# A change to a kernel

A Trainium2 kernel in raw Bass. Each change is traced through the code before it is run; then its result is given, and at the end why.

## The inputs

From the reference program:

~~~python
D_MODEL = 1024
BATCH = 1
SEQ = 512
DEPTH = 2
CHUNK = 64
EPS = 1e-6
NEG_INF = -1e30
ATTN_HEADS = 8
ATTN_KV_HEADS = 2
ATTN_GROUP = ATTN_HEADS // ATTN_KV_HEADS
ATTN_HEAD_DIM = 64
ATTN_WIDTH = ATTN_HEADS * ATTN_HEAD_DIM
ATTN_KV_WIDTH = ATTN_KV_HEADS * ATTN_HEAD_DIM
WINDOW = 128
WINDOW_CHUNKS = WINDOW // CHUNK
BAND = WINDOW_CHUNKS * CHUNK
NUM_BUCKETS = 32
MAX_DISTANCE = 128
POOL_WIDTH = D_MODEL // 2
POOL_WINDOWS = (2, 4, 8, 16)
POOL_GROUPS = len(POOL_WINDOWS)
POOL_GROUP_DIM = POOL_WIDTH // POOL_GROUPS
SSM_WIDTH = D_MODEL
SSM_HEAD_DIM = 64
SSM_HEADS = SSM_WIDTH // SSM_HEAD_DIM
SSM_GROUPS = 4
SSM_HEADS_PER_GROUP = SSM_HEADS // SSM_GROUPS
SSM_STATE = 128
SSM_CONV = 4
SSM_CHUNK = CHUNK
SSM_CONV_DIM = SSM_WIDTH + 2 * SSM_GROUPS * SSM_STATE
N_BRANCHES = 3
IN_WIDTH = sum(IN_SPLITS)
kernel_name = "hybrid_gated_streaming_block"
_drawn_inputs = setup_inputs
def setup_inputs(seed: int = 0) -> dict:
    key = jax.random.key(seed)
    ks = jax.random.split(key, 24)
    f32 = jnp.float32
    def nrm(k, shape, sc):
        return jax.random.normal(k, shape, f32) * sc
    dt0 = jnp.exp(jax.random.uniform(ks[12], (DEPTH, SSM_HEADS), f32, float(np.log(1e-3)), float(np.log(1e-1))))
    return {
        'x': nrm(ks[0], (BATCH, SEQ, D_MODEL), 1.0),
        'c': nrm(ks[1], (BATCH, D_MODEL), 1.0),
        'w_ada': nrm(ks[2], (DEPTH, D_MODEL, 3 * D_MODEL), 0.5 * D_MODEL ** -0.5),
        'b_ada': nrm(ks[3], (DEPTH, 3 * D_MODEL), 0.02),
        'norm_w': 1.0 + nrm(ks[4], (DEPTH, D_MODEL), 0.02),
        'w_in': nrm(ks[5], (DEPTH, D_MODEL, IN_WIDTH), D_MODEL ** -0.5),
        'rel_bias': nrm(ks[6], (NUM_BUCKETS, ATTN_HEADS), 0.5),
        'attn_sinks': nrm(ks[7], (DEPTH, ATTN_HEADS), 1.0),
        'pool_w': nrm(ks[8], (DEPTH, POOL_GROUPS, POOL_GROUP_DIM, POOL_GROUP_DIM), POOL_GROUP_DIM ** -0.5),
        'pool_scale': 1.0 + nrm(ks[9], (DEPTH, POOL_WIDTH), 0.1),
        'conv_w': nrm(ks[10], (DEPTH, SSM_CONV, SSM_CONV_DIM), SSM_CONV ** -0.5),
        'conv_b': nrm(ks[11], (DEPTH, SSM_CONV_DIM), 0.02),
        'dt_bias': dt0 + jnp.log(-jnp.expm1(-dt0)),
        'a_log': jnp.log(jax.random.uniform(ks[13], (DEPTH, SSM_HEADS), f32, 1.0, 16.0)),
        'd_skip': 1.0 + nrm(ks[14], (DEPTH, SSM_HEADS), 0.1),
        'ssm_norm_w': 1.0 + nrm(ks[15], (DEPTH, SSM_WIDTH), 0.02),
        'w_pa': nrm(ks[16], (DEPTH, ATTN_WIDTH, D_MODEL), ATTN_WIDTH ** -0.5),
        'w_pb': nrm(ks[17], (DEPTH, POOL_WIDTH, D_MODEL), POOL_WIDTH ** -0.5),
        'w_pc': nrm(ks[18], (DEPTH, SSM_WIDTH, D_MODEL), SSM_WIDTH ** -0.5),
        'w_out': nrm(ks[19], (DEPTH, D_MODEL, D_MODEL), D_MODEL ** -0.5),
        'final_norm_w': 1.0 + nrm(ks[20], (D_MODEL,), 0.02),
    }
def setup_inputs(seed=0):
    import zlib
    import numpy as np
    out = dict(_drawn_inputs(seed))
    spreads = {}
    factors = {'norm_w': 6.944,
     'rel_bias': 4.758,
     'attn_sinks': 8.0,
     'pool_scale': 4.02,
     'conv_b': 64.0,
     'd_skip': 200.0,
     'ssm_norm_w': 192.149,
     'final_norm_w': 27.304,
     'a_log': 2.864}
    for name, (base, spread) in spreads.items():
        noise = np.random.default_rng([zlib.crc32(name.encode()), seed]).standard_normal(out[name].shape)
        drawn = base * np.exp(spread * noise) if base else spread * noise
        out[name] = __import__('jax').numpy.asarray(drawn.astype(out[name].dtype))
    for name, factor in factors.items():
        out[name] = (out[name] * factor).astype(out[name].dtype)
    return out
~~~

## The kernel

This version passes the check below. Parts that the changes do not touch are left out, as marked.

~~~python
from contextlib import ExitStack
import numpy as np
import concourse.bass as bass
from concourse import mybir
F32 = mybir.dt.float32
F32R = mybir.dt.float32r
ALU = mybir.AluOpType
ACT = mybir.ActivationFunctionType
AX_X = mybir.AxisListType.X
ds = bass.ds
P = 128
SEQ, D, DEPTH = 512, 1024, 2
CHUNK = 64
PAIR = 2 * CHUNK
PAIRS = SEQ // PAIR
KT = D // P
# ... lines 17 to 22 left out
PW = D // 2
BT_ = PW // P
SH, SG, SP_, SN = 16, 4, 64, 128
HPG = SH // SG
CONV = 4
CONV_DIM = D + 2 * SG * SN
CT = CONV_DIM // P
# ... lines 30 to 33 left out
U_QKV, U_GA, U_Z, U_XBC, U_MIX, U_B, U_C, U_OUT, COUPLES = 0, 3, 5, 9, 17, 29, 37, 45, 49
MIX = 3
V_BADA, V_NORM, V_PSC, V_CB, V_CW, V_SNW = 0, 24, 32, 36, 52, 116
V_ROWS = 124
# ... lines 38 to 53 left out
        self.eng, self.sem = eng, sem
    def __call__(self):
        self.eng.sem_inc(self.sem, 1)
class Chain:
    def __init__(self, eng, sem, settle):
        self.eng, self.sem, self.settle, self.base, self.n = eng, sem, settle, 0, 0
    def link(self, ins):
        ins.then_inc(self.sem, 1)
        self.n += 1
        self.eng.wait_ge(self.sem, self.base + self.n)
    def loop(self, count, per):
        base, n = self.base, self.n
        self.settle()
        with self.eng.Fori(0, count) as i:
            self.base, self.n = base + n + i * per, 0
            yield i
            assert self.n == per, (self.n, per)
        self.base, self.n = base, n + count * per
def build(nc, x, c, w_ada, b_ada, norm_w, w_in, rel_bias, attn_sinks, pool_w, pool_scale, conv_w, conv_b, dt_bias,
# ... lines 73 to 82 left out
    with ExitStack() as ctx:
        def sb(name, shape, dt=F32):
            return ctx.enter_context(nc.sbuf_tensor(name, shape, dt))
        def sem(name):
            return ctx.enter_context(nc.semaphore(name))
        def sem2(name):
            return [sem(f"{name}{b}") for b in range(2)]
        xT = sb("xT", [P, KT, SEQ])
        h_hi = sb("h_hi", [P, KT, SEQ], F32R)
        h_lo = sb("h_lo", [P, KT, SEQ], F32R)
        y_hi = sb("y_hi", [P, KT, SEQ], F32R)
# ... lines 94 to 106 left out
        tri = sb("tri", [P, CHUNK])
        later = sb("later", [P, P])
        cols = sb("cols", [P, DEPTH, V_ROWS])
        lcol = sb("lcol", [P, V_ROWS + 24 + KT])
        fcol = sb("fcol", [P, 2 * KT])
        mod = sb("mod", [P, DEPTH, 24])
        dtraw = sb("dtraw", [P, KT * SH])
        dtok = sb("dtok", [P, 2, PAIRS, SH])
        decb = sb("decb", [P, 2 * PAIRS, SH])
        sink = sb("sink", [P, DEPTH, HEADS])
        hpar = sb("hpar", [SH, 4, DEPTH])
        dskip = sb("dskip", [P, DEPTH, KT])
        sm = sb("sm", [P, 5, HEADS])
        icnt = sb("icnt", [P, BT_, 16])
        buf_r, buf_d, buf_w, buf_x, buf_s = (tmp[:, 1024 * i:1024 * (i + 1)] for i in range(5))
        buf_b = tmp[:, 5120:5632]
        qkv = big[:, 0:10 * SEQ].rearrange("p (t n) -> p t n", n=SEQ)
        merged = qkv
        csum = big[:, 8 * SEQ:9 * SEQ + 16]
        pgate = big[:, 9 * SEQ + 16:10 * SEQ + 16]
        dg = buf_d[0:SH, 512:512 + 2 * PAIRS * SH].rearrange("p (c h) -> p c h", h=SH)
        gate, pooled = misc[:, 0, :], misc[:, 1, :]
        cvb = misc
        dt_hi = y_hi[:, 0:1, 0:DTW].rearrange("p a n -> p (a n)")
        dt_lo = y_lo[:, 0:1, 0:DTW].rearrange("p a n -> p (a n)")
        k_swap = buf_b
# ... lines 133 to 138 stand in the diff
        psA = ctx.enter_context(nc.psum_tensor("psA", [P, 1024], F32))
        psB = ctx.enter_context(nc.psum_tensor("psB", [P, 1024], F32))
        psC = ctx.enter_context(nc.psum_tensor("psC", [P, 1024], F32))
        psC0, psC1 = psC[:, 0:512], psC[:, 512:1024]
# ... lines 143 to 146 left out
        s_pw, s_bias = sem("poolw_loaded"), sem("bias_loaded")
# ... lines 148 to 158 left out
        s_h32, s_hhi, s_h = sem("h_f32"), sem("h_hi_done"), sem("h_ready")
        s_dtp, s_dtx, s_dte, s_dtu, s_dtl = (sem(n) for n in ("dt_product", "dt_biased", "dt_exp", "dt_one_plus",
                                                              "dt_log"))
        s_acum, s_ea, s_dg = sem("acum_done"), sem("exp_acum"), sem("decay_diag")
        s_dtT, s_dtc = sem("dt_transposed"), sem("dt_tokens")
        s_ksw = sem("k_swapped")
# ... lines 165 to 171 stand in the diff
        s_xdt, s_cbm, s_W, s_xds = sem("xdt"), sem("cb_masked"), sem("cb_decayed"), sem("x_decayed")
        s_E, s_Ec = sem("exp_spread"), sem("exp_spread_copied")
        s_yo, s_st, s_stz, s_stu = sem("y_off"), sem("states"), sem("state_zeroed"), sem("state_updated")
        s_yd, s_yu, s_yz, s_ysq = sem("y_diag"), sem("y_combined"), sem("y_gated"), sem("y_squared")
        s_yn, s_y = sem("y_norm_product"), sem("y_normed")
        s_pm = sem("pool_product")
        s_yb32, s_ybh, s_yb = sem("yb_f32"), sem("yb_hi_done"), sem("yb_ready")
        s_gate = sem("gate_ready")
        s_ych, s_yc = sem("yc_hi_done"), sem("yc_ready")
        s_acc, s_mh, s_m, s_res = sem("merged_f32"), sem("merged_hi_done"), sem("merged_ready"), sem("residual")
# ... lines 182 to 185 left out
        def at(buf, i):
            if isinstance(i, int):
                return buf[:, i]
            return buf[:, ds(i, 1)].rearrange("p a n -> p (a n)")
        def col_at(i):
            return slice(i, i + 1) if isinstance(i, int) else ds(i, 1)
# ... lines 192 to 194 left out
        def heads_of(buf, h, n):
            return buf.rearrange("p (h n) -> p h n", h=h, n=n)
# ... lines 197 to 206 left out
        def _(sp):
# ... lines 208 to 224 left out
            sp.dma_start(icnt[:, :, :], inv_count.unsqueeze(0).broadcast_to([P, BT_, 16])).then_inc(s_small, 16)
# ... lines 226 to 232 left out
            sp.dma_start(band.rearrange("h (q r) -> h q r", r=BANDW),
                         stage_band.unsqueeze(1).broadcast_to([HEADS, CHUNK, BANDW])).then_inc(s_bndw, 16)
            sp.wait_ge(s_bndw, 16)
            def load(l, u, b, w, col, kt=KT):
                sp.wait_ge(s_split[b], (l * COUPLES + u) * 2)
                sp.dma_start(raw[:, b, 0:kt, :],
                             w[ds(l, 1), :, :, ds(col, P)].rearrange("a p k n -> (a p) k n")).then_inc(s_raw[b], 16)
# ... lines 240 to 243 left out
            with sp.Fori(0, DEPTH) as l:
# ... lines 245 to 258 left out
                sp.dma_start(poolw[:, :, :], pool_w_t[ds(l, 1)].rearrange("a p g n -> (a p) g n")).then_inc(s_pw, 16)
# ... lines 260 to 277 left out
        def _(pool):
            carry = Carrier(pool, s_gwait)
# ... lines 280 to 299 left out
            def split(l, u, b, kt=KT):
                for k in range(0, kt, BT_):
                    if k == 0:
                        pool.wait_ge(s_hi[b], l * COUPLES + u + 1)
                    nc.gpsimd.tensor_tensor(w_lo[:, b, k:k + BT_, :], raw[:, b, k:k + BT_, :],
                                            w_hi[:, b, k:k + BT_, :].bitcast(F32), ALU.subtract
                                            ).then_inc(s_split[b], 2 * BT_ // kt)
# ... lines 307 to 310 left out
            with pool.Fori(0, DEPTH) as l:
# ... lines 312 to 314 left out
                carry()
                nc.gpsimd.tensor_copy(dt_hi[:, 0:KT * SH], dtraw[:, :]).then_inc(s_dth, 1)
                pool.wait_ge(s_dth, l + 1)
                nc.gpsimd.tensor_tensor(dt_lo[:, 0:KT * SH], dtraw[:, :], dt_hi[:, 0:KT * SH].bitcast(F32),
                                        ALU.subtract).then_inc(s_dts, 1)
                section(l, 1, U_MIX - 1)
                with pool.Fori(0, PAIRS) as p:
# ... lines 322 to 324 left out
                    for m in range(2):
                        split(l, u + 1 + m, 0)
                        split(l, u + 1 + m, 1, BT_)
                section(l, U_B, KT, BT_)
                section(l, U_C, COUPLES - U_C)
        @block.tensor
        def _(pe):
# ... lines 332 to 348 stand in the diff
                    last = mm(psC0[:, t:t + 1], sum_sq[:, t * P:(t + 1) * P], ones[:, 0:1])
                last.then_inc(s_stat, 1)
            def spread(ps, sems, n):
                pe.wait_ge(sems[3], n)
                for t in range(4):
                    last = mm(ps[:, t * P:(t + 1) * P], q_inv[:, t:t + 1].broadcast_to([P, P]), ident[:, :])
# ... lines 355 to 357 left out
            for l in range(DEPTH):
                nc.tensor.transpose(psC0[:, l * P:l * P + V_ROWS], stage_v[0:V_ROWS, l, :],
                                    ident[0:V_ROWS, 0:V_ROWS])
            nc.tensor.transpose(psC0[:, 2 * P:2 * P + 2 * KT], stage_e[0:2 * KT, :],
# ... lines 362 to 364 left out
            for i in range(KT):
                for e in range(2):
                    last = mm(psC1[e * 64:(e + 1) * 64, 256 + 2 * i:258 + 2 * i],
                              ident[0:SH, 2 * i + e:2 * i + e + 1].broadcast_to([SH, 64]), hpar[:, 2, :])
# ... lines 369 to 420 left out
            def seg_sums(l, p):
                pe.wait_ge(s_R, l * PAIRS + p + 1)
                pe.wait_ge(s_yu, l * PAIRS + p)
                for half in range(2):
                    last = mm(psA[:, half * 512:(half + 1) * 512], later[:, :],
                              buf_r[:, half * 512:(half + 1) * 512])
                last.then_inc(s_diff, 1)
                for i in range(KT):
                    last = nc.tensor.transpose(psB[:, i * P:(i + 1) * P], xbc[:, i, p * PAIR:(p + 1) * PAIR],
                                               ident[:, :])
                last.then_inc(s_xtr, 1)
                pe.wait_ge(s_yb32, l * PAIRS + p)
                pe.wait_ge(s_y, l * PAIRS + p)
                for g in range(SG):
                    for par in range(2):
                        tok = slice((2 * p + par) * CHUNK, (2 * p + par + 1) * CHUNK)
                        mm(psC0[par * 64:(par + 1) * 64, g * 64:(g + 1) * 64], xbc[:, KT + g, tok],
                           xbc[:, KT + SG + g, tok])
                for g in range(SG):
                    last = nc.tensor.transpose(psC1[:, g * P:(g + 1) * P],
                                               xbc[:, KT + g, p * PAIR:(p + 1) * PAIR], ident[:, :])
                last.then_inc(s_cb, 1)
# ... lines 443 to 458 left out
            def states(l, p, par):
# ... lines 460 to 467 left out
                last.then_inc(s_st, 1)
            def y_diag(l, p):
                pe.wait_ge(s_Ec, l * PAIRS + p + 1)
                pe.wait_ge(s_W, l * PAIRS + p + 1)
                carry()
                for h in range(SH):
                    for par in range(2):
# ... lines 475 to 477 left out
                        last = mm(psA[e * 64:(e + 1) * 64, c0:c0 + 64],
                                  buf_x[rows, h * 64:(h + 1) * 64], buf_w[rows, h * 64:(h + 1) * 64])
                last.then_inc(s_yd, 1)
            def pool_mm(l, p):
                pe.wait_ge(s_evac[0], l * COUPLES + U_MIX + p * MIX + 1)
                pe.wait_ge(s_stu, (l * PAIRS + p + 1) * 2)
                mm(psC0, poolw[:, p, :], pooled).then_inc(s_pm, 1)
            def norm_mm(l, p):
                pe.wait_ge(s_ysq, l * PAIRS + p + 1)
                for g in range(SG):
                    for t in range(2):
                        last = mm(psC1[:, g:g + 1], buf_x[:, (2 * g + t) * P:(2 * g + t + 1) * P], ones[:, 0:1],
# ... lines 490 to 497 stand in the diff
                    cut = slice(k * SH, k * SH + P)
                    mm(psC0, dt_hi[:, cut], h_hi[:, k, :], k == 0, False)
                    mm(psC0, dt_hi[:, cut], h_lo[:, k, :], False, False)
                    last = mm(psC0, dt_lo[:, cut], h_hi[:, k, :], False, k == KT - 1)
                last.then_inc(s_dtp, 1)
                with pe.Fori(1, U_XBC) as u:
                    h_tile(l, u, 0)
                    h_tile(l, u, 1)
                for b in range(2):
                    pe.wait_ge(s_evac[b], l * COUPLES + U_XBC)
                for t in range(PAIRS):
                    last = nc.tensor.transpose(psC1[:, t * P:(t + 1) * P], qkv[:, 5, t * P:(t + 1) * P], ident[:, :])
                last.then_inc(s_vT, 1)
                pe.wait_ge(s_dg, l + 1)
                carry()
                for t in range(PAIRS):
                    nc.tensor.transpose(psC0[:, t * SH:(t + 1) * SH], buf_d[0:SH, t * P:(t + 1) * P],
                                        ident[0:SH, 0:SH])
                    nc.tensor.transpose(psC0[:, (PAIRS + t) * SH:(PAIRS + t + 1) * SH],
                                        buf_w[0:SH, 512 + t * P:512 + (t + 1) * P], ident[0:SH, 0:SH])
                mm(psC0[:, P:2 * P], ones[0:SH, :], buf_d[0:SH, 512:512 + 2 * PAIRS * SH]).then_inc(s_dtT, 1)
                pe.wait_ge(s_ksw, (l + 1) * 32)
                pe.wait_ge(s_yu, l * PAIRS)
                carry()
                for p in range(PAIRS):
                    u = U_XBC + 2 * p
# ... lines 524 to 552 stand in the diff
                    norm_mm(l, p)
                    tile(l, u + 2, 1, y_hi, y_lo, 0, BT_)
                    spread(psC1, grp, l * PAIRS + p + 1)
                pe.wait_ge(s_yb, (l + 1) * PAIRS)
                carry()
                with pe.Fori(U_B, U_C) as u:
                    h_tile(l, u, 0)
                    tile(l, u, 1, y_hi, y_lo, BT_, BT_)
                with pe.Fori(U_C, U_OUT) as u:
# ... lines 562 to 570 stand in the diff
                spread(psC0, rms, l + 2)
            pe.wait_ge(s_fn, KT)
            for t in range(PAIRS):
                ps = psA if t % 2 == 0 else psB
# ... lines 575 to 580 left out
        def _(act):
            def f(o, i, func, **kw):
                return nc.scalar.activation(o, i, func, **kw)
            def w_hi_part(l, u, b, kt=KT):
                act.wait_ge(s_tile[b], l * COUPLES + u)
                act.wait_ge(s_raw[b], (l * COUPLES + u) * 16 + 16)
                f(w_hi[:, b, 0:kt, :], raw[:, b, 0:kt, :], ACT.Copy).then_inc(s_hi[b], 1)
            def squares(j, base, l=None, updated=None):
                for b in range(2):
                    if l is not None:
# ... lines 591 to 594 left out
                    f(misc[:, b, :], at(xT, j * 2 + b), ACT.Square, scale=D ** -0.5).then_inc(s_sq, 1)
# ... lines 596 to 601 left out
            f(fcol[:, 0:KT], psC0[:, 2 * P:2 * P + KT], ACT.Silu).then_inc(s_cact, 1)
            act.wait_ge(s_small, 16 * N_SMALL)
            f(hpar[:, 3, :], hpar[:, 1, :], ACT.Exp).then_inc(s_ea0, 1)
            for t in range(PAIRS):
                ps = psA if t % 2 == 0 else psB
                act.wait_ge(s_xT, t + 1)
                f(xT[:, :, t * P:(t + 1) * P], ps[:, :].rearrange("p (k n) -> p k n", n=P), ACT.Copy).then_inc(s_xc, 1)
            act.wait_ge(s_xc, PAIRS)
            with act.Fori(0, KT // 2) as j:
                squares(j, 0)
            seed(rms, 1)
            act.wait_ge(s_bndw, 16)
# ... lines 614 to 623 stand in the diff
                    f(dst, main[b][:, :], func).then_inc(s_evac[b], 1)
                for b in range(2):
                    evac(0, b, qkv[:, b], ACT.Copy)
                act.wait_ge(s_dtx, l + 1)
                f(buf_d[0:SH, 512:1024], buf_d[0:SH, 0:512], ACT.Abs).then_inc(s_act, 1)
                act.wait_ge(s_act, l + 1)
                f(buf_w[0:SH, 0:512], buf_d[0:SH, 512:1024], ACT.Exp, scale=-1.0).then_inc(s_dte, 1)
                for b in range(2):
                    evac(1, b, qkv[:, 2 + b], ACT.Copy)
                act.wait_ge(s_dtu, l + 1)
                f(buf_r[0:SH, 0:512], buf_w[0:SH, 512:1024], ACT.Ln).then_inc(s_dtl, 1)
                for b in range(2):
                    evac(2, b, qkv[:, 4 + b], ACT.Copy)
                act.wait_ge(s_evac[0], l * COUPLES + 3)
                for e in range(2):
                    act.dma_start(k_swap[e * 64:(e + 1) * 64, :],
                                  qkv[(1 - e) * 64:(2 - e) * 64, 4, :]).then_inc(s_ksw, 16)
                act.wait_ge(s_acum, l + 1)
                f(ea[:, :], buf_r[0:SH, 512:1024], ACT.Exp).then_inc(s_ea, 1)
# ... lines 643 to 645 left out
                def evac_z(j, b):
                    act.wait_ge(s_tile[b], l * COUPLES + j + (U_Z + 1))
                    f(at(zs, j * 2 + b), main[b][:, :], ACT.Silu).then_inc(s_evac[b], 1)
# ... lines 649 to 655 left out
                with act.Fori(0, PAIRS) as p:
                    def first_tap(i):
                        b = i % 2
                        if i < 3:
                            w_hi_part(l, p * 2 + (U_XBC + i // 2 + 1), b)
                        act.wait_ge(s_xbc, l * CT + p * 4 + max(i - 1, 0))
                        act.wait_ge(s_tile[b], l * COUPLES + p * 2 + (U_XBC + i // 2 + 1))
                        f(cvb[:, b, :], main[b][:, :], ACT.Identity, bias=lcol[:, ds(p * 4 + (V_CB + i), 1)],
                          scale=lcol[:, ds(p * 4 + (V_CW + (CONV - 1) * CT + i), 1)]).then_inc(s_cv, 1)
                    def conv_silu(i):
                        b = i % 2
                        act.wait_ge(s_evac[b], l * COUPLES + p * 2 + (U_XBC + i // 2 + 1))
                        f(at(xbc, p * 4 + i), cvb[:, b, :], ACT.Silu).then_inc(s_xbc, 1)
                    w_hi_part(l, p * 2 + U_XBC, 1)
                    act.wait_ge(s_nm, l * PAIRS + p + 1)
                    for h in range(HEADS):
                        f(buf_d[:, h * P:(h + 1) * P], buf_r[:, h * P:(h + 1) * P], ACT.Exp,
                          bias=sm[:, 1, h:h + 1], accum_out=sm[:, 2, h:h + 1])
                    f(sm[:, 3, :], sm[:, 3, :], ACT.Exp).then_inc(s_ex, 1)
# ... lines 675 to 687 stand in the diff
                with act.Fori(0, PAIRS) as p:
                    u = p * MIX + U_MIX
                    def sigmoid(m):
                        w_hi_part(l, u + (2 + m), 0)
                        act.wait_ge(s_tile[0], l * COUPLES + u + (2 + m))
                        act.wait_ge(s_evac[1], l * COUPLES + u + (1 + m))
                        f(gate, main[0][:, :], ACT.Sigmoid).then_inc(s_evac[0], 1)
                    w_hi_part(l, u, 1)
                    act.wait_ge(s_diff, l * PAIRS + p + 1)
# ... lines 697 to 700 left out
                    f(buf_b, psC1, ACT.Copy).then_inc(s_btk, 1)
                    w_hi_part(l, u + 1, 0)
                    act.wait_ge(s_E, l * PAIRS + p + 1)
                    act.wait_ge(s_xds, l * PAIRS + p + 1)
                    f(buf_d, psA[:, :], ACT.Copy).then_inc(s_Ec, 1)
                    evac(u, 1, pgate, ACT.Silu, BT_)
# ... lines 707 to 711 left out
                    act.wait_ge(s_yb32, l * PAIRS + p + 1)
                    f(at(y_hi, p + BT_), buf_b, ACT.Copy).then_inc(s_ybh, 1)
                    seed(grp, l * PAIRS + p + 1)
                    sigmoid(1)
                def gate_tile(u, kt):
                    w_hi_part(l, u, 1, kt)
                    w_hi_part(l, u + 1, 0)
                    act.wait_ge(s_tile[0], l * COUPLES + u + 1)
                    act.wait_ge(s_evac[1], l * COUPLES + u)
                    f(gate, main[0][:, :], ACT.Sigmoid).then_inc(s_evac[0], 1)
                def yc_hi(k):
                    f(at(y_hi, k), at(xbc, k), ACT.Copy, scale=lcol[:, ds(k + V_SNW, 1)]).then_inc(s_ych, 1)
                act.wait_ge(s_y, (l + 1) * PAIRS)
                with act.Fori(0, BT_) as m:
                    gate_tile(m + U_B, BT_)
                    yc_hi(m)
                with act.Fori(BT_, KT) as m:
                    gate_tile(m + U_B, BT_)
                act.wait_ge(s_tile[1], l * COUPLES + U_C)
                with act.Fori(BT_, KT) as k:
# ... lines 732 to 741 stand in the diff
                seed(rms, l + 2)
            for t in range(PAIRS):
                ps = psA if t % 2 == 0 else psB
                act.wait_ge(s_fT, t + 1)
                f(stage_x[:, t, :], ps[:, :], ACT.Copy).then_inc(s_fc, 1)
# ... lines 747 to 750 left out
        def _(dve):
            ch = Chain(dve, s_dve, Carrier(dve, s_dwait))
            tt, ts_, stt = nc.vector.tensor_tensor, nc.vector.tensor_scalar, nc.vector.scalar_tensor_tensor
            def add_squares(j, b, base):
                dve.wait_ge(s_sq, base + j * 2 + (b + 1))
                tt(sum_sq, sum_sq, misc[:, b, :], ALU.add).then_inc(s_sum, 1)
                dve.wait_ge(s_sum, base + j * 2 + (b + 1))
            def inverse_root(sems, summed, n, ps):
                dve.wait_ge(summed, n)
                ts_(q_mean, ps[:, 0:4], EPS, None, ALU.add).then_inc(sems[0], 1)
# ... lines 761 to 764 left out
                tt(q_inv, q_inv, q_tmp, ALU.mult).then_inc(sems[3], 1)
# ... lines 766 to 768 left out
            nc.vector.tensor_copy(fcol[:, KT:2 * KT], psC0[:, 2 * P + KT:2 * P + 2 * KT]).then_inc(s_cols, 1)
# ... lines 770 to 776 left out
            ts_(hpar[:, 3, :], hpar[:, 3, :], -1.0, None, ALU.mult)
            ch.link(nc.vector.memset(sum_sq, 0.0))
            for j in ch.loop(KT // 2, 0):
                for b in range(2):
                    add_squares(j, b, 0)
            inverse_root(rms, s_stat, 1, psC0)
            dve.wait_ge(s_cact, 1)
            dve.wait_ge(s_cols, 2)
            for l in ch.loop(DEPTH, 2):
                dve.wait_ge(s_adam, l)
                ch.link(nc.vector.memset(ada_acc, 0.0))
                for j in ch.loop(KT // 2, 0):
                    for b in range(2):
                        dve.wait_ge(s_ada[b], (l * (KT // 2) + j) * 16 + 16)
                        stt(ada_acc, slab[b], fcol[:, ds(j * 2 + b, 1)], ada_acc, ALU.mult, ALU.add
                            ).then_inc(s_adau[b], 1)
                        dve.wait_ge(s_adau[b], l * (KT // 2) + j + 1)
                dve.wait_ge(s_adam, l + 1)
                ch.link(tt(at(mod, l), psA[:, 0:24], at(cols, l)[:, V_BADA:V_BADA + 24], ALU.add))
# ... lines 796 to 818 stand in the diff
                dve.wait_ge(s_dtp, l + 1)
                ts_(v, psC0[0:SH, :], hpar[:, 0, ds(l, 1)], None, ALU.add).then_inc(s_dtx, 1)
                dve.wait_ge(s_dte, l + 1)
                ts_(u_, e_, 1.0, None, ALU.add).then_inc(s_dtu, 1)
                dve.wait_ge(s_dtu, l + 1)
                ch.link(stt(d2, u_, -1.0, e_, ALU.add, ALU.subtract))
                ch.link(nc.vector.reciprocal(e_, u_))
                ch.link(tt(d2, d2, e_, ALU.mult))
                dve.wait_ge(s_dtl, l + 1)
                ch.link(tt(ln, ln, d2, ALU.subtract))
                ch.link(stt(v, v, 0.0, ln, ALU.max, ALU.add))
                ts_(u_, v, hpar[:, 3, ds(l, 1)], None, ALU.mult)
                ch.link(nc.vector.memset(e_[:, 0:CHUNK], 0.0))
                for c_ in range(2 * PAIRS):
                    cut = slice(c_ * CHUNK, (c_ + 1) * CHUNK)
                    last = nc.vector.tensor_tensor_scan(out=acum[:, cut], data0=u_[:, cut], data1=e_[:, 0:CHUNK],
                                                        initial=0.0, op0=ALU.add, op1=ALU.add)
# ... lines 836 to 838 left out
                tt(dg, ident[0:SH, 0:SH].unsqueeze(1).broadcast_to([SH, 2 * PAIRS, SH]),
                   chunk_end.unsqueeze(2).broadcast_to([SH, 2 * PAIRS, SH]), ALU.mult).then_inc(s_dg, 1)
# ... lines 841 to 847 left out
                nc.vector.tensor_copy(dtok[:, :, :, :].rearrange("p w t h -> p (w t h)"), psC0[:, 0:P])
                nc.vector.tensor_copy(decb[:, :, :].rearrange("p c h -> p (c h)"), psC0[:, P:2 * P]
                                      ).then_inc(s_dtc, 1)
                for b in range(2):
                    dve.wait_ge(s_evac[b], l * COUPLES + U_Z)
                def conv_taps(p, i):
                    b = i % 2
                    dve.wait_ge(s_cv, l * CT + p * 4 + (i + 1))
                    for tap in range(CONV - 2, -1, -1):
                        back = CONV - 1 - tap
                        ins = stt(cvb[:, b, back:SEQ], main[b][:, 0:SEQ - back],
                                  lcol[:, col_at(p * 4 + (V_CW + tap * CT + i))], cvb[:, b, back:SEQ],
                                  ALU.mult, ALU.add)
                        if tap:
                            ch.link(ins)
                        else:
                            ins.then_inc(s_evac[b], 1)
                def attention(p):
                    dve.wait_ge(s_sc, l * PAIRS + p + 1)
                    ch.link(stt(buf_r, psA[:, :], ATT_SCALE, buf_s, ALU.mult, ALU.add))
                    if isinstance(p, int):
                        ch.link(nc.vector.memset(heads_of(buf_r[0:CHUNK, :], HEADS, P)[:, :, CHUNK:P], NEG_INF))
                    ch.link(nc.vector.tensor_reduce(out=sm[:, 0, :], in_=heads_of(buf_r, HEADS, P), axis=AX_X,
                                                    op=ALU.max))
                    ch.link(tt(sm[:, 0, :], sm[:, 0, :], at(sink, l), ALU.max))
                    ts_(sm[:, 1, :], sm[:, 0, :], -1.0, None, ALU.mult)
                    tt(sm[:, 3, :], at(sink, l), sm[:, 0, :], ALU.subtract).then_inc(s_nm, 1)
                    conv_taps(p, 0)
                    dve.wait_ge(s_ex, l * PAIRS + p + 1)
                    ch.link(tt(sm[:, 4, :], sm[:, 2, :], sm[:, 3, :], ALU.add))
                    ch.link(nc.vector.reciprocal(sm[:, 4, :], sm[:, 4, :]))
# ... lines 879 to 920 stand in the diff
                    cbm = pooled[:, 0:SG * 64]
                    tt(heads_of(cbm, SG, 64), heads_of(psC0[:, 0:SG * 64], SG, 64),
                       tri[:, :].unsqueeze(1).broadcast_to([P, SG, 64]), ALU.mult).then_inc(s_cbm, 1)
# ... lines 924 to 926 left out
                    for g in range(SG):
                        cut = slice(g * 256, (g + 1) * 256)
                        last = stt(heads_of(buf_w[:, cut], HPG, 64), heads_of(buf_d[:, cut], HPG, 64), 1.0,
                                   cbm[:, g * 64:(g + 1) * 64].unsqueeze(1).broadcast_to([P, HPG, 64]), ALU.min,
# ... lines 931 to 936 stand in the diff
                    ch.link(nc.vector.tensor_tensor_scan(out=csum[:, 16:16 + SEQ], data0=main[0][:, :],
                                                         data1=csum[:, 0:1].broadcast_to([P, SEQ]), initial=0.0,
                                                         op0=ALU.add, op1=ALU.add))
                    ch.settle()
# ... lines 941 to 947 stand in the diff
                        dve.wait_ge(s_st, l * 2 * PAIRS + p * 2 + (par + 1))
# ... lines 949 to 954 stand in the diff
                    dve.wait_ge(s_yd, l * PAIRS + p + 1)
                    y_d = buf_d.rearrange("p (i a q) -> p i a q", a=2, q=64)
                    ch.link(tt(y_d, y_d, psA[:, :].rearrange("p (a i q) -> p i a q", a=2, q=64), ALU.add))
                    for i in range(KT):
                        last = stt(xbc[:, i, tok], xbc[:, i, tok], gskip[:, i:i + 1], buf_d[:, i * P:(i + 1) * P],
                                   ALU.mult, ALU.add)
                    last.then_inc(s_yu, 1)
                    merge_a(0)
                    dve.wait_ge(s_yu, l * PAIRS + p + 1)
# ... lines 964 to 970 stand in the diff
                    merge_a(1)
                    dve.wait_ge(grp[4], l * PAIRS + p + 1)
# ... lines 973 to 978 stand in the diff
                    dve.wait_ge(s_acc, n)
                    dve.wait_ge(s_tile[1], l * COUPLES + u + 1)
                    dve.wait_ge(s_evac[0], l * COUPLES + u + 1)
                    tt(buf_r[:, 0:512], main[1][:, :], gate, ALU.mult).then_inc(s_evac[1], 1)
                    dve.wait_ge(s_evac[1], l * COUPLES + u + 1)
                    tt(at(merged, m), at(merged, m), buf_r[:, 0:512], ALU.add).then_inc(s_acc, 1)
                def yc_lo(k):
                    dve.wait_ge(s_ych, l * KT + k + 1)
                    stt(at(y_lo, k), at(xbc, k), lcol[:, ds(k + V_SNW, 1)], at(y_hi, k).bitcast(F32), ALU.mult,
                        ALU.subtract).then_inc(s_yc, 1)
                def merged_lo(k):
                    dve.wait_ge(s_mh, l * KT + k + 1)
                    tt(at(h_lo, k), at(merged, k), at(h_hi, k).bitcast(F32), ALU.subtract).then_inc(s_m, 1)
                with dve.Fori(0, BT_) as m:
                    merge(0, m)
                    yc_lo(m)
                with dve.Fori(BT_, KT) as m:
                    merge(0, m)
                with dve.Fori(BT_, KT) as k:
# ... lines 998 to 1006 left out
                with dve.Fori(0, KT // 2) as j:
                    for b in range(2):
                        dve.wait_ge(s_tile[b], l * COUPLES + j + (U_OUT + 1))
# ... lines 1010 to 1014 left out
            dve.wait_ge(rms[4], DEPTH + 1)
# ... lines 1016 to 1037 left out
~~~

## The check

Each version is built for the chip and then run in the instruction-level simulator with its race detector on. The run must end, and the outputs must be finite and agree with the reference within bounds. A version can fail by a data race, a semaphore race, a deadlock, NaN or inf, wrong values, a read of memory that it has not written, or a refusal by the build. The simulator fills memory that was never written with NaN and refuses most reads of bytes that still belong to an earlier tile.

## Change 1, to the kernel above

~~~diff
--- before.py
+++ after.py
@@ -133,6 +133,7 @@
         v_tok = buf_x[:, 0:512].rearrange("p (t n) -> p t n", n=P)
         v_mix = buf_x[:, 512:1024].rearrange("p (t n) -> p t n", n=P)
         gmod = lcol[:, V_ROWS:V_ROWS + 24]
+        h_tmp = [t[:, i * 512:(i + 1) * 512] for t in (buf_w, buf_r) for i in range(2)]
         sum_sq = buf_x[:, 0:512]
         gskip = lcol[:, V_ROWS + 24:V_ROWS + 24 + KT]
         main = [ctx.enter_context(nc.psum_tensor(f"main{b}", [P, SEQ], F32)) for b in range(2)]
@@ -165,7 +166,7 @@
         s_vT, s_vx = sem("v_transposed"), sem("v_tokens")
         s_sc, s_nm, s_ex, s_pr = sem("scores"), sem("neg_max"), sem("probs_exp"), sem("probs_normed")
         s_pT, s_pTc, s_pv = sem("probs_transposed"), sem("probsT_copied"), sem("pv_product")
-        s_yt, s_yth, s_ya = sem("ya_f32"), sem("ya_hi_done"), sem("ya_ready")
+        s_ya = sem("ya_ready")
         s_cv, s_xbc = sem("conv_first_tap"), sem("xbc_ready")
         s_R, s_diff, s_dec = sem("seg_rhs"), sem("seg_sums"), sem("decay")
         s_xtr, s_cb, s_btk = sem("x_tokens"), sem("cb_product"), sem("b_tokens")
@@ -332,17 +333,19 @@
             carry = Carrier(pe, s_pwait)
             def mm(o, a, b_, start=True, stop=True):
                 return nc.tensor.matmul(o, a, b_, start=start, stop=stop)
-            def tile(l, u, b, rhs_hi, rhs_lo, k0=0, kt=KT):
+            def tile(l, u, b, rhs_hi, rhs_lo, k0=0, kt=KT, ready=None):
                 pe.wait_ge(s_evac[b], l * COUPLES + u)
                 for k in range(kt):
                     if k % BT_ == 0:
                         pe.wait_ge(s_split[b], (l * COUPLES + u) * 2 + (k + BT_) * 2 // kt)
+                    if ready is not None:
+                        pe.wait_ge(ready, l * KT + k + 1)
                     mm(main[b][:, :], w_hi[:, b, k, :], rhs_hi[:, k0 + k, :], k == 0, False)
                     mm(main[b][:, :], w_hi[:, b, k, :], rhs_lo[:, k0 + k, :], False, False)
                     last = mm(main[b][:, :], w_lo[:, b, k, :], rhs_hi[:, k0 + k, :], False, k == kt - 1)
                 last.then_inc(s_tile[b], 1)
-            def h_tile(l, u, b):
-                tile(l, u, b, h_hi, h_lo)
+            def h_tile(l, u, b, ready=None):
+                tile(l, u, b, h_hi, h_lo, ready=ready)
             def sum_squares(n):
                 pe.wait_ge(s_sum, n)
                 for t in range(PAIRS):
@@ -490,8 +493,7 @@
                                   t == 0, t == 1)
                 last.then_inc(s_yn, 1)
             with pe.Fori(0, DEPTH) as l:
-                pe.wait_ge(s_h, (l + 1) * KT)
-                h_tile(l, 0, 0)
+                h_tile(l, 0, 0, s_h)
                 h_tile(l, 0, 1)
                 pe.wait_ge(s_dts, l + 1)
                 for k in range(KT):
@@ -524,29 +526,36 @@
                     scores(l, p)
                     h_tile(l, u, 0)
                     h_tile(l, u, 1)
+                    h_tile(l, u + 1, 0)
                     probs_t(l, p)
-                    h_tile(l, u + 1, 0)
+                    h_tile(l, u + 1, 1)
                     if p == 0:
                         pe.wait_ge(s_dtc, l + 1)
                         pe.wait_ge(s_vx, l + 1)
                     pv(l, p)
-                    h_tile(l, u + 1, 1)
-                pe.wait_ge(s_xbc, (l + 1) * CT)
-                pe.wait_ge(s_stz, l + 1)
-                pe.wait_ge(s_ya, (l + 1) * PAIRS)
-                pe.wait_ge(s_pw, (l + 1) * 16)
                 for p in range(PAIRS):
                     u = U_MIX + MIX * p
-                    seg_sums(l, p)
-                    h_tile(l, u, 0)
+                    if p == 0:
+                        h_tile(l, u, 0)
+                        pe.wait_ge(s_xbc, (l + 1) * CT)
+                        seg_sums(l, p)
+                        h_tile(l, u, 1)
+                        pe.wait_ge(s_stz, l + 1)
+                    else:
+                        seg_sums(l, p)
+                        h_tile(l, u, 0)
                     exp_spread(l, p)
                     y_off(l, p, 0)
                     states(l, p, 0)
-                    h_tile(l, u, 1)
+                    h_tile(l, *((u + 1, 0) if p == 0 else (u, 1)))
                     y_off(l, p, 1)
                     states(l, p, 1)
-                    h_tile(l, u + 1, 0)
+                    if p > 0:
+                        h_tile(l, u + 1, 0)
                     y_diag(l, p)
+                    if p == 0:
+                        pe.wait_ge(s_ya, (l + 1) * PAIRS)
+                        pe.wait_ge(s_pw, (l + 1) * 16)
                     tile(l, u + 1, 1, y_hi, y_lo, 0, BT_)
                     pool_mm(l, p)
                     h_tile(l, u + 2, 0)
@@ -562,9 +571,9 @@
                     h_tile(l, u, 0)
                     pe.wait_ge(s_yc, (l + 1) * KT)
                     tile(l, u, 1, y_hi, y_lo)
-                pe.wait_ge(s_m, (l + 1) * KT)
-                carry()
-                with pe.Fori(U_OUT, COUPLES) as u:
+                h_tile(l, U_OUT, 0, s_m)
+                h_tile(l, U_OUT, 1)
+                with pe.Fori(U_OUT + 1, COUPLES) as u:
                     h_tile(l, u, 0)
                     h_tile(l, u, 1)
                 sum_squares((l + 2) * KT)
@@ -614,10 +623,10 @@
             with act.Fori(0, DEPTH) as l:
                 for b in range(2):
                     w_hi_part(l, 0, b)
-                with act.Fori(0, KT // 2) as j:
-                    for b in range(2):
-                        act.wait_ge(s_h32, l * KT + j * 2 + b + 1)
-                        f(at(h_hi, j * 2 + b), buf_w[:, b * 512:(b + 1) * 512], ACT.Copy).then_inc(s_hhi, 1)
+                with act.Fori(0, KT // 4) as j:
+                    for b in range(4):
+                        act.wait_ge(s_h32, l * KT + j * 4 + b + 1)
+                        f(at(h_hi, j * 4 + b), h_tmp[b], ACT.Identity, bias=gmod[:, ds(j * 4 + b, 1)]).then_inc(s_hhi, 1)
                 def evac(u, b, dst, func, kt=KT):
                     w_hi_part(l, u + 1, b, kt)
                     act.wait_ge(s_tile[b], l * COUPLES + u + 1)
@@ -675,13 +684,10 @@
                     first_tap(0)
                     first_tap(1)
                     conv_silu(0)
+                    first_tap(2)
+                    conv_silu(1)
                     act.wait_ge(s_pT, l * PAIRS + p + 1)
                     f(buf_w, psB[:, :], ACT.Copy).then_inc(s_pTc, 1)
-                    first_tap(2)
-                    conv_silu(1)
-                    act.wait_ge(s_yt, l * PAIRS + p + 1)
-                    f(y_hi[:, 0:BT_, ds(p * PAIR, PAIR)], buf_r[:, 0:512].rearrange("p (i n) -> p i n", n=PAIR),
-                      ACT.Copy).then_inc(s_yth, 1)
                     first_tap(3)
                     conv_silu(2)
                     conv_silu(3)
@@ -732,10 +738,13 @@
                     yc_hi(k)
                 with act.Fori(0, KT) as m:
                     gate_tile(m + U_C, KT)
-                w_hi_part(l, U_OUT, 1)
-                with act.Fori(0, KT) as k:
+                def merged_hi(k):
                     act.wait_ge(s_acc, l * 2 * KT + k + (KT + 1))
                     f(at(h_hi, k), at(merged, k), ACT.Copy).then_inc(s_mh, 1)
+                with act.Fori(0, KT - 1) as k:
+                    merged_hi(k)
+                w_hi_part(l, U_OUT, 1)
+                merged_hi(KT - 1)
                 with act.Fori(0, KT // 2 - 1) as j:
                     squares(j, (l + 1) * KT, l, l * COUPLES + j + (U_OUT + 1))
                 squares(KT // 2 - 1, (l + 1) * KT, None, (l + 1) * COUPLES)
@@ -796,23 +805,20 @@
                 gain = at(mod, l)[:, KT:2 * KT]
                 stt(gain, gain, 1.0, at(cols, l)[:, V_NORM:V_NORM + KT], ALU.add, ALU.mult).then_inc(s_mod, 1)
             dve.wait_ge(s_mod, DEPTH)
-            for l in ch.loop(DEPTH, 111):
+            for l in ch.loop(DEPTH, 115):
                 nc.vector.tensor_copy(lcol[:, 0:V_ROWS], at(cols, l))
                 nc.vector.tensor_copy(gmod, at(mod, l))
                 nc.vector.tensor_copy(gskip, at(dskip, l))
                 dve.wait_ge(rms[4], l + 1)
-                for j in ch.loop(KT // 2, 1):
-                    t = [buf_w[:, b * 512:(b + 1) * 512] for b in range(2)]
-                    dve.wait_ge(s_h, l * KT + j * 2)
-                    tt(t[0], at(xT, j * 2), psC0, ALU.mult)
-                    ch.link(tt(t[1], at(xT, j * 2 + 1), psC0, ALU.mult))
-                    for b in range(2):
-                        ts_(t[b], t[b], gmod[:, ds(j * 2 + (KT + b), 1)], gmod[:, ds(j * 2 + b, 1)], ALU.mult,
-                            ALU.add).then_inc(s_h32, 1)
-                    for b in range(2):
-                        dve.wait_ge(s_hhi, l * KT + j * 2 + (b + 1))
-                        tt(at(h_lo, j * 2 + b), t[b], at(h_hi, j * 2 + b).bitcast(F32), ALU.subtract
-                           ).then_inc(s_h, 1)
+                for j in ch.loop(KT // 4, 0):
+                    dve.wait_ge(s_h, l * KT + j * 4)
+                    for b in range(4):
+                        stt(h_tmp[b], at(xT, j * 4 + b), gmod[:, ds(j * 4 + (KT + b), 1)], psC0, ALU.mult,
+                            ALU.mult).then_inc(s_h32, 1)
+                    for b in range(4):
+                        dve.wait_ge(s_hhi, l * KT + j * 4 + (b + 1))
+                        stt(at(h_lo, j * 4 + b), h_tmp[b], gmod[:, ds(j * 4 + b, 1)],
+                            at(h_hi, j * 4 + b).bitcast(F32), ALU.add, ALU.subtract).then_inc(s_h, 1)
                 v, d2 = buf_d[0:SH, 0:512], buf_d[0:SH, 512:1024]
                 e_, u_ = buf_w[0:SH, 0:512], buf_w[0:SH, 512:1024]
                 ln, acum = buf_r[0:SH, 0:512], buf_r[0:SH, 512:1024]
@@ -879,42 +885,43 @@
                     probs = heads_of(buf_d, HEADS, P)
                     tt(probs, probs, sm[:, 4, :].unsqueeze(2).broadcast_to([P, HEADS, P]), ALU.mult
                        ).then_inc(s_pr, 1)
-                    conv_taps(p, 1)
-                    conv_taps(p, 2)
+                    for i in range(1, 4):
+                        conv_taps(p, i)
                     dve.wait_ge(s_pv, l * PAIRS + p + 1)
                     tok = tok_at(p)
-                    tt(buf_r[:, 0:512].rearrange("p (i a q) -> p i a q", i=BT_, a=2),
-                       psC0.rearrange("p (a i q) -> p i a q", a=2, i=BT_),
-                       qkv[:, 6:10, tok].rearrange("p i (a q) -> p i a q", a=2), ALU.mult).then_inc(s_yt, 1)
-                    dve.wait_ge(s_yth, l * PAIRS + p + 1)
+                    ch.link(tt(buf_r[:, 0:512].rearrange("p (i a q) -> p i a q", i=BT_, a=2),
+                               psC0.rearrange("p (a i q) -> p i a q", a=2, i=BT_),
+                               qkv[:, 6:10, tok].rearrange("p i (a q) -> p i a q", a=2), ALU.mult))
+                    ch.link(nc.vector.tensor_copy(y_hi[:, 0:BT_, tok], heads_of(buf_r[:, 0:512], BT_, PAIR)))
                     tt(y_lo[:, 0:BT_, tok], heads_of(buf_r[:, 0:512], BT_, PAIR), y_hi[:, 0:BT_, tok].bitcast(F32),
                        ALU.subtract).then_inc(s_ya, 1)
-                    conv_taps(p, 3)
                 dve.wait_ge(s_bias, (l + 1) * 128)
                 attention(0)
-                for p in ch.loop(PAIRS - 1, 13):
+                for p in ch.loop(PAIRS - 1, 15):
                     attention(p + 1)
+                per_head = [P, SH, 64]
+                def seg_rhs(p):
+                    tt(heads_of(buf_r, SH, 64), at(dtok[:, 1], p).unsqueeze(2).broadcast_to(per_head),
+                       tri[:, :].unsqueeze(1).broadcast_to(per_head), ALU.mult).then_inc(s_R, 1)
+                dve.wait_ge(s_ya, (l + 1) * PAIRS)
+                seg_rhs(0)
                 nc.vector.memset(csum[:, 0:16], 0.0)
                 nc.vector.memset(buf_s, 0.0).then_inc(s_stz, 1)
                 dve.wait_ge(s_stz, l + 1)
                 dve.wait_ge(s_xbc, (l + 1) * CT)
-                for p in ch.loop(PAIRS, 11):
+                def mix(p):
                     u = p * MIX + U_MIX
                     tok = tok_at(p)
-                    per_head = [P, SH, 64]
                     hv = [heads_of(b_, SH, 64) for b_ in (buf_r, buf_d, buf_x, buf_s)]
                     r_h, d_h, x_h, s_h_ = hv
                     def merge_a(m):
                         dve.wait_ge(s_tile[1], l * COUPLES + u + (2 + m))
                         dve.wait_ge(s_evac[0], l * COUPLES + u + (2 + m))
                         tt(at(merged, p * 2 + m), main[1][:, :], gate, ALU.mult).then_inc(s_evac[1], 1)
-                    dve.wait_ge(s_st, l * 2 * PAIRS + p * 2)
-                    tt(r_h, dtok[:, 1, ds(p, 1), :].rearrange("p a h -> p (a h)").unsqueeze(2).broadcast_to(per_head),
-                       tri[:, :].unsqueeze(1).broadcast_to(per_head), ALU.mult).then_inc(s_R, 1)
                     dve.wait_ge(s_xtr, l * PAIRS + p + 1)
                     dve.wait_ge(s_yn, l * PAIRS + p)
                     tt(x_h, heads_of(psB[:, :], SH, 64),
-                       dtok[:, 0, ds(p, 1), :].rearrange("p a h -> p (a h)").unsqueeze(2).broadcast_to(per_head),
+                       at(dtok[:, 0], p).unsqueeze(2).broadcast_to(per_head),
                        ALU.mult).then_inc(s_xdt, 1)
                     dve.wait_ge(s_cb, l * PAIRS + p + 1)
                     dve.wait_ge(s_pm, l * PAIRS + p)
@@ -931,6 +938,7 @@
                                    ALU.mult)
                     last.then_inc(s_W, 1)
                     dve.wait_ge(s_xdt, l * PAIRS + p + 1)
+                    dve.wait_ge(s_diff, l * PAIRS + p + 1)
                     tt(r_h, x_h, d_h[:, :, CHUNK - 1].unsqueeze(2).broadcast_to(per_head), ALU.mult
                        ).then_inc(s_xds, 1)
                     dve.wait_ge(s_tile[0], l * COUPLES + u + 1)
@@ -941,7 +949,7 @@
                     ch.link(tt(pooled, csum[:, 16:16 + SEQ], csum[:, ds(16 - (2 << p), SEQ)], ALU.subtract))
                     few = sm[:, 0:2, :].rearrange("p a h -> p (a h)")
                     ch.link(tt(few, pooled[:, 0:16], at(icnt, p), ALU.mult))
-                    ch.link(stt(pooled, pooled, icnt[:, ds(p, 1), 15:16].rearrange("p a b -> p (a b)"),
+                    ch.link(stt(pooled, pooled, at(icnt, p)[:, 15:16],
                                 main[0][:, :], ALU.mult, ALU.subtract))
                     tt(pooled[:, 0:16], few, main[0][:, 0:16], ALU.subtract).then_inc(s_evac[0], 1)
                     for par in range(2):
@@ -949,6 +957,8 @@
                         ch.link(tt(s_h_, s_h_, at(decb, p * 2 + par).unsqueeze(2).broadcast_to(per_head), ALU.mult))
                         tt(buf_s, buf_s, psC[:, :], ALU.add).then_inc(s_stu, 1)
                         dve.wait_ge(s_stu, l * 2 * PAIRS + p * 2 + (par + 1))
+                    if not isinstance(p, int):
+                        seg_rhs(p + 1)
                     dve.wait_ge(s_yo, l * 2 * PAIRS + p * 2 + 2)
                     dve.wait_ge(s_Ec, l * PAIRS + p + 1)
                     ch.link(tt(buf_d, buf_d, psB[:, :], ALU.mult))
@@ -964,7 +974,7 @@
                     tt(xbc[:, 0:KT, tok], xbc[:, 0:KT, tok], zs[:, :, tok], ALU.mult).then_inc(s_yz, 1)
                     dve.wait_ge(s_pm, l * PAIRS + p + 1)
                     dve.wait_ge(s_evac[1], l * COUPLES + u + 1)
-                    stt(buf_b, psC0, lcol[:, ds(p + V_PSC, 1)], pgate, ALU.mult, ALU.mult).then_inc(s_yb32, 1)
+                    stt(buf_b, psC0, lcol[:, col_at(p + V_PSC)], pgate, ALU.mult, ALU.mult).then_inc(s_yb32, 1)
                     dve.wait_ge(s_ybh, l * PAIRS + p + 1)
                     tt(at(y_lo, p + BT_), buf_b, at(y_hi, p + BT_).bitcast(F32), ALU.subtract).then_inc(s_yb, 1)
                     inverse_root(grp, s_yn, l * PAIRS + p + 1, psC1)
@@ -973,6 +983,9 @@
                     y_p = xbc[:, 0:KT, tok].rearrange("p (g t) n -> p g t n", t=2)
                     tt(y_p, y_p, heads_of(psC1, SG, P).unsqueeze(2).broadcast_to([P, SG, 2, P]), ALU.mult
                        ).then_inc(s_y, 1)
+                for p in ch.loop(PAIRS - 1, 11):
+                    mix(p)
+                mix(PAIRS - 1)
                 def merge(branch, m):
                     u = m + (U_B, U_C)[branch]
                     n = l * 2 * KT + m + branch * KT
~~~

### Trace

1. The hunks, in order.
- `h_tmp`: four 512-column views, two in `buf_w` and two in `buf_r`.
- `s_yt` and `s_yth` go.
- `tile`/`h_tile` gain `ready`, a wait per k. Layer entry uses `s_h`, and `U_OUT` uses `s_m`.
- PE attention: `h_tile(u+1,0)` moves before `probs_t`, and `h_tile(u+1,1)` before `pv`.
- PE mix: p == 0 has its own order, and the waits on `s_xbc`, `s_stz`, `s_ya` and `s_pw` move.
- ACT: h_hi is made in fours with a bias from `gmod`, conv steps are reordered, the y_hi copy is dropped, and `w_hi_part(l, U_OUT, 1)` moves.
- DVE: the h loop is `ch.loop(KT // 4, 0)` with `stt`, y_hi is copied on DVE, `conv_taps(p, 3)` moves up, `seg_rhs` is split out, a wait on `s_diff` is added, the last `mix` is peeled, and 111 becomes 115.

2. Does the chain count agree? The old body has 4*1 from h, 14 from `attention(0)`, 3*13 and 4*11, which is 101, so 10 remain for the dt part and the rest. The new body has 0 + 16 + 3*15 + 3*11 + 11 = 105. Adding 10 gives 115, which matches.

3. Are the `ready` waits right? At l = 0, k = 0 waits for 1 and k = 7 for 8. At l = 1 they run 9 to 16. `s_h` rises once per `h_lo` tile, after `s_hhi` for that tile, so both halves exist. The dt product overwrites psC0 only after `h_tile(l,0,0)` has passed all eight. That closes psC0.

4. Can `merged_hi` overwrite h_hi while PE reads it, now that `w_hi_part(l, U_OUT, 1)` no longer precedes it? The last `gate_tile` waits `s_tile[0] >= l*49 + 45`, which is the end of `h_tile(44, 0)`. The b = 1 tiles of U_C read y_hi and y_lo. ACT has therefore passed the last reader of h. Unit 45 on b = 0 got its weights from that same `gate_tile`, so no cycle appears.

5. Does the attention order deadlock? At p = 0, u = 9, PE `h_tile(10,0)` needs `s_evac[0] >= 10`. That comes from `conv_taps(0,0)`, which needs only `first_tap(0)`. ACT `first_tap(2)` then waits tile[0] >= 11, which that tile gives. `conv_silu(1)` needs `conv_taps(p,1)`, which DVE reaches after `s_pr`. PE `probs_t` needs `s_pr` too. `first_tap(3)` needs tile[1] >= 11, from `h_tile(10,1)`, which needs `conv_taps(p,1)`. DVE reaches `s_pv` after tap 3, and PE's `pv` does not need DVE beyond that. The order goes through; p = 3 ends with unit 17 on b = 0 prepared by `first_tap(2)`.

6. Mix, p = 0: `h_tile(17,0)` runs before the `s_xbc` wait and touches only h and main[0], freed by `conv_taps(3,2)`. `h_tile(18,0)` now follows `states(0)` and needs evac[0] >= 18. DVE gives that before it waits on `s_st`, and ACT issued `w_hi_part(18,0)` before its `s_E` wait. `seg_sums` needs `s_R` = 1, raised after DVE waited `s_ya`, so psC0 has been read. `s_pw` and `s_ya` stand before the y tile and `pool_mm`.

7. `seg_rhs(p + 1)` writes buf_r after `s_st` has reached both halves, so `states` has read it. It runs for loop values 0, 1 and 2, and `seg_rhs(0)` stands before, giving four increments. The write of `r_h` (x decayed) could meet `seg_sums` reading buf_r; the new `s_diff` wait closes it. In the peeled mix, `ds(16 - (2 << 3), SEQ)` starts at 0, and `col_at` covers the integer index.

8. Operands: each new `stt` has one PSUM input at most (psC0). The algebra is xT*gain*inv, then plus shift minus h_hi, with ACT adding the same shift through `bias`. The values agree.

9. What did the removed links order? The old h loop ran two `tt` without `gmod`, the second as `ch.link(tt(t[1], ...))`, then `ts_` reading `gmod`. The link's wait, by in-order completion, also proved `tensor_copy(gmod, at(mod, l))` finished. Now the sequence is `tensor_copy(gmod, ...)`, `tensor_copy(gskip, ...)`, `dve.wait_ge(rms[4], l + 1)`, settle, `dve.wait_ge(s_h, l * KT)`, then `stt(..., gmod[:, ds(j * 4 + (KT + b), 1)], psC0, ...)`. Does any of these wait for the copy? None of the three copies increments anything. `rms[4]` comes from PE's spread, caused by statistics that precede the copies. `s_h >= 0` at l = 0 is met at once, and `>= 8` at l = 1 was met in the earlier layer. Settle is a `sem_inc` that nothing here waits on. ACT's own read is covered through `s_h32`, but DVE's first scalar read is not.

10. Is same-engine order enough? The Trainium skill's VectorE page says the DRAIN does not make a same-engine read-after-write safe, with a [P,1] scalar operand read stale; it also says one intervening DVE op removed the effect in measurement. The `gskip` copy stands between, so silicon may return good values, but no semaphore orders the pair. The surrounding code waits on its own completion for its dependent DVE reads.

11. A similar place: `tt(y_lo[:, 0:BT_, tok], heads_of(buf_r...))` is now the last op of `attention`. The next `attention` writes buf_r after `s_sc` only, where the old `conv_taps(p, 3)` links stood between. The waits of `scores` are left out, so this remains a weaker point, a write after a read on one engine.

12. Weighing: slot order, counts and deadlock all close. The remaining defect is the read of `gmod` by DVE with no completion wait after its copy, met on the first trip of layer 0 and on every schedule. The forecast is a reported data race, with doubt over whether the detector accepts program order on DVE with an instruction between.

Verdict before the run: it fails with a data race (chance of passing: 42 in 100).

### Result

The version failed with a data race.

~~~text
RaceCondition: Single-core race (core 0)
READ(lcol) without proper synchronization with prior op WRITE(lcol) which is DVE instruction #45, but this READ is only synchronized with DVE instructions through #43.
Prior Instruction I-4167 : DVE TensorCopy out=[dt.float32@lcol_set+124:[[156, 128], [1, 24]]] in=[dt.float32@mod_set:R[DVE_tmp_4172][[48, 128], [1, 24]]] 
Current Instruction I-4195 : DVE TensorScalarPtr out=[dt.float32@tmp_set+2048:[[5632, 128], [1, 512]]] in=[dt.float32@xT_set:R[DVE_tmp_4200][[4096, 128], [1, 512]], dt.float32@lcol_set:R[DVE_tmp_4206][[156, 128], [1, 1]], dt.float32@psC_set:[[1024, 128], [1, 512]]] op0=AluOpType.mult reverse0=False op1=AluOpType.mult reverse1=False apply_transpose=False is_tensor_scalar_addr=False is_scalar_tensor_tensor=True is_tensor_tensor_scan=False negate_second_output=False  update:S[h_f32]++1
~~~

## Trying a fix

Step 9 found it: the prior write is `tensor_copy(gmod, ...)`, DVE #45; the read is the first `stt` on `gmod`, synchronized only through #43. Linking the later `gskip` copy covers all three copies. Step 11's `buf_r` reuse also lost its links and gets an `s_ya` wait.

~~~diff
--- before.py
+++ after.py
@@ -806,8 +806,8 @@
                 stt(gain, gain, 1.0, at(cols, l)[:, V_NORM:V_NORM + KT], ALU.add, ALU.mult).then_inc(s_mod, 1)
             dve.wait_ge(s_mod, DEPTH)
-            for l in ch.loop(DEPTH, 115):
+            for l in ch.loop(DEPTH, 116):
                 nc.vector.tensor_copy(lcol[:, 0:V_ROWS], at(cols, l))
                 nc.vector.tensor_copy(gmod, at(mod, l))
-                nc.vector.tensor_copy(gskip, at(dskip, l))
+                ch.link(nc.vector.tensor_copy(gskip, at(dskip, l)))
                 dve.wait_ge(rms[4], l + 1)
                 for j in ch.loop(KT // 4, 0):
@@ -871,4 +871,5 @@
                 def attention(p):
                     dve.wait_ge(s_sc, l * PAIRS + p + 1)
+                    dve.wait_ge(s_ya, l * PAIRS + p)
                     ch.link(stt(buf_r, psA[:, :], ATT_SCALE, buf_s, ALU.mult, ALU.add))
                     if isinstance(p, int):
~~~

The link waits for the last of the three `lcol` copies before any scalar read, and the chain count rises by one to 116. The `s_ya` wait counts only increments of DVE instructions already issued, so it adds no cycle; at p = 0 it asks for the former layer's total. The remaining risk is a second race in the reordered attention or mix parts, whose waits are partly left out, hidden by this early stop. Chance of passing: 77 in 100.

The patched version passed the check.

The pass confirms the repair of the `gmod` read and the count of 116; the patched version was not run on a chip. The `gskip` link cures the fault. No run tested the `s_ya` wait alone, so whether the reuse of `buf_r` needed it is not proven; that depends partly on the left-out waits of `scores`. The change stays whole, at the price of two waits of DVE on its own work.

## Why change 1 failed

The rule comes from the message: a read must be synchronized with the completion of the same-engine write it depends on. In the passing kernel `ch.link(tt(t[1], ...))` stood before `ts_`, the first reader of `gmod`, and its wait covered the copies.

The Trainium skill's VectorE page says DRAIN does not make such a read safe, but one intervening DVE op removed the stale read in measurement. The `gskip` copy intervenes, so a stale read on a chip is unlikely by that measurement, but neither version was run on one.

The trace in hindsight. Step 9 decided it. One sentence of step 7 is false: without the new `s_diff` wait the write of `r_h` could not meet `seg_sums` reading buf_r, because DVE had already waited for `s_xtr` at `l * PAIRS + p + 1`, which PE raises after those matmuls. The added wait is harmless and redundant. The recount of step 2 holds. The result settles the doubt in step 12 about whether the checker accepts program order with one instruction between: it does not. The second place, in step 11, was never tested by itself: the failing run stopped before it, and the patched version adds `dve.wait_ge(s_ya, l * PAIRS + p)` there. Steps 5, 7 and 11 lean partly on left-out lines of `probs_t`, `pv`, `states` and `scores`.

To carry over. When DVE operations are fused and a completion wait between them disappears, list every earlier write that the wait also covered, here small copies into `lcol`, and check that the new first reader still comes after a wait that proves them complete.
